# Hybrid transformer block: recurrent mixing, three-branch attention and gated feed-forward

A Trainium2 kernel in Tile, and a series of changes to it. Each change is traced through the code, then its result is given.

The kernel processes 512 tokens of width 1024: it normalises and projects them, runs a chunked recurrent branch with eight chunks of 64, runs attention with compressed and two dense branches, merges both, and ends with a gated feed-forward layer. Weights pass through rotating `raw`, `whi` and `wlo` buffers, where each fp32 operand becomes a high and a low float32r part so that the PE can sum several products in PSUM. PSUM is shared by four "mm" banks, two "a" banks and two "b" banks. The attention loop walks twelve `units`; scores run two units ahead of transposes and values, and `SC` and `CT` hold the compressed probabilities. Data dependencies are derived from the accesses in code order, while `manual_schedule` blocks keep the named engines in the written order and `after` adds edges on one engine.

## The inputs

The reference program's inputs, by name, type and shape:

~~~text
x: float32 [1, 512, 1024]
attn_norm_g: float32 [1, 1024]
w_in: float32 [1, 1024, 5144]
rel_bias: float32 [32, 8]
q_norm_g: float32 [1, 64]
k_norm_g: float32 [1, 64]
cmp_pe_k: float32 [1, 32, 64]
cmp_w1_k: float32 [1, 2048, 256]
cmp_w2_k: float32 [1, 256, 64]
cmp_pe_v: float32 [1, 32, 64]
cmp_w1_v: float32 [1, 2048, 256]
cmp_w2_v: float32 [1, 256, 64]
rwkv_mu: float32 [1, 1792]
rwkv_w0: float32 [1, 512]
rwkv_w2: float32 [1, 64, 512]
rwkv_a0: float32 [1, 512]
rwkv_a2: float32 [1, 64, 512]
rwkv_g2: float32 [1, 128, 512]
rwkv_k_k: float32 [1, 512]
rwkv_k_a: float32 [1, 512]
rwkv_r_k: float32 [1, 8, 64]
rwkv_ln_g: float32 [1, 512]
rwkv_ln_b: float32 [1, 512]
w_proj_a: float32 [1, 512, 1024]
w_proj_b: float32 [1, 512, 1024]
w_out: float32 [1, 1024, 1024]
ffn_norm_g: float32 [1, 1024]
w_up: float32 [1, 1024, 5632]
conv_w: float32 [1, 3, 5632]
conv_b: float32 [1, 5632]
w_down: float32 [1, 2816, 1024]
~~~

## The kernel

This version passes the check below. Parts that the changes do not touch are left out, as marked.

~~~python
import functools
import itertools
import math
from contextlib import ExitStack
import numpy as np
import concourse.bass as bass
import concourse.tile as tile
from concourse import mybir
from concourse._compat import with_exitstack
F32 = mybir.dt.float32
F32R = mybir.dt.float32r
I32 = mybir.dt.int32
AF = mybir.ActivationFunctionType
ALU = mybir.AluOpType
AX = mybir.AxisListType
PSUM = bass.MemoryType.PSUM
DRAM = bass.MemoryType.DRAM
S = 512
D = 1024
NT = S // 128
KT = D // 128
DH = 64
H = 8
NH2 = H // 2
C = 64
NCH = S // C
DFF = 2816
NF = DFF // 128
NFH = NF // 2
NCMP = 31
NEG = -1e30
NGA = 1
NGB = 7
DECAY = math.exp(-0.5)
O_Q, O_KC, O_VC, O_KS, O_VS, O_KW, O_VW, O_GATE, O_RWKV, O_GA, O_GB = (
    0, 512, 640, 768, 896, 1024, 1152, 1280, 1304, 3096, 4120)
W_SW = O_RWKV - O_KS
ROWS = {}
# ... lines 39 to 44 left out
NROWS = _n
NR0 = ROWS["ffn_norm_g"][0]
DBG = {}
# ... lines 48 to 57 left out
    def bucket(n):
        m = np.maximum(n, 1).astype(np.float32)
        ratio = np.log(m / np.float32(16)) / np.float32(math.log(8.0))
        large = np.minimum(16 + (ratio * np.float32(16)).astype(np.int32), 31)
        return np.where(n < 16, n, large)
# ... lines 63 to 69 left out
def hybrid_block(ctx: ExitStack, tc: tile.TileContext, A: dict, out: bass.AP):
    nc = tc.nc
    v, sc, te = nc.vector, nc.scalar, nc.tensor
    NWARM = 15
    def dbg(name, ap):
        if name in DBG:
            nc.sync.dma_start(DBG[name], ap)
    x_in = A["x"][0]
    w_in = A["w_in"][0]
    cp = ctx.enter_context(tc.tile_pool(name="const", bufs=1))
    ps = ctx.enter_context(tc.tile_pool(name="psum", bufs=1, space=PSUM))
    hp = ctx.enter_context(tc.tile_pool(name="hT", bufs=1))
    dp = ctx.enter_context(tc.tile_pool(name="dram", bufs=1, space=DRAM))
    wp = ctx.enter_context(tc.tile_pool(name="w", bufs=1))
    def pool(name, side="left"):
        cm = tc.tile_pool(name=name, bufs=1, side=side)
        return cm, cm.__enter__()
    def close(cm):
        cm.__exit__(None, None, None)
    def bank(tag, bufs, shape=(128, 512)):
        return ps.tile(list(shape), F32, name="ps_" + tag, tag=tag, bufs=bufs)
    def mmb():
        return bank("mm", 4)
    def pa():
        return bank("a", 2)
    def pb():
        return bank("b", 2)
    def mm(o, l, r, start, stop):
        te.matmul(o, lhsT=l, rhs=r, start=start, stop=stop)
    def mm_on(o, l, r, stop):
        te.matmul(o, lhsT=l, rhs=r, start=False, stop=stop, skip_group_check=True)
    def act(o, i, f=AF.Copy, **kw):
        sc.activation(o, i, f, **kw)
    def tt(o, a, b, op):
        v.tensor_tensor(o, a, b, op=op)
    def ts(o, a, s1, s2, op0=ALU.mult, op1=ALU.add):
        if s2 is None:
            v.tensor_scalar(o, a, s1, None, op0=op0)
        else:
            v.tensor_scalar(o, a, s1, s2, op0=op0, op1=op1)
    def stt(o, a, s, b, op0=ALU.mult, op1=ALU.add):
        v.scalar_tensor_tensor(o, a, s, b, op0=op0, op1=op1)
    kc = cp.tile([128, 416], F32, name="kc")
    ident, mask, ones, cmask = kc[:, 0:128], kc[:, 128:256], kc[:, 256:384], kc[:, 384:416]
    prm = cp.tile([128, NROWS], F32, name="prm")
    cw = cp.tile([128, 4, 2 * NF], F32, name="cw")
    xp_cm, xp = pool("x")
    xt = xp.tile([128, NT, D], F32, name="xt")
    eps1 = xp.tile([128, 1], F32, name="eps1")
    v.memset(eps1, 1e-6)
    one = xp.tile([128, 1], F32, name="one")
    v.memset(one, 1.0)
    warm = xp.tile([128, 128], F32, name="warm")
    v.memset(warm, 1.0)
    act(one, one, AF.Sqrt)
    pr0 = xp.tile([8, 128], F32, name="pr0")
# ... lines 126 to 130 left out
    pra = xp.tile([NR0, 128], F32, name="pra")
# ... lines 132 to 137 left out
    ang = cp.tile([128, 8], F32, name="ang")
    def col(name, i=0):
        r0, n = ROWS[name]
        return prm[:, r0 + i:r0 + i + 1]
    def cols(name):
        r0, n = ROWS[name]
        return prm[:, r0:r0 + n]
    def rstd(ap, n, eps=1e-6, tag=""):
        p, w = ap.shape
        m, y = (cp.tile([128, 32], F32, name=k, tag=k + tag, bufs=2)[0:p, 0:w] for k in ("rs_m", "rs_y"))
# ... lines 148 to 153 left out
    def square_sums(ss, h, xt, t, hf):
        cs = slice(512 * hf, 512 * hf + 512)
        act(h[:, cs], xt[:, t, cs], AF.Square, accum_out=ss[:, t, hf:hf + 1])
# ... lines 157 to 159 left out
        def part(k):
            return pts[k % 4][:, 256 * (k // 4):256 * (k // 4) + 256]
# ... lines 162 to 168 left out
    def norm_tiles(pool_):
        return (cp.tile([128, NT, 2], F32, name="ss", tag="ss"),
                [pool_.tile([128, D], F32, name="h", tag="h", bufs=NT) for _ in range(NT)])
    hh = hp.tile([128, KT, S], F32R, name="hh", tag="hh")
    hl = hp.tile([128, KT, S], F32R, name="hl", tag="hl")
    order = [f for i in range(NFH) for f in (i, NFH + i)]
    QUARTERED = {n: ((0 if n % 2 == 0 else 6 if n < 11 else 2), c)
                 for n, c in zip(range(5, 21), (4, 5, 4, 5, 4, 5, 7, 6, 7, 4, 5, 4, 6, 7, 7, 7))}
    def weight_tiles():
        def cols(w, o, kt=KT, eng=v):
            return w[:, o:o + 128], kt, 128, eng
# ... lines 180 to 220 left out
    BASE, SPAN = (3, NFH + 2), 1024
    WSUM = {j: [dp.tile([512, SPAN], F32, name=f"wsum{j}{h}") for h in range(2)] for j in (2, 3, 4)}
    QUARTER_TILES = {"top": ("B11", "B12"), "mid": (2, "B21"), "low": (4, "B22"), "third": (3,)}
    def up_quarter(name, o, n):
        r, c = 512 * (name[1] == "2"), DFF * (name[2] == "1") + o
        return A["w_up"][0][r:r + 512, c:c + n]
    def quarter(name, f):
        if type(name) is str:
            return up_quarter(name, 128 * f, 128)
        h = f >= NFH
        return WSUM[name][h][:, 128 * (f - BASE[h]):128 * (f - BASE[h]) + 128]
# ... lines 232 to 238 left out
    PACE = {**{i: 1 for i in (*range(8, 26), 37, 39, 41, *range(43, 49), 57)},
            **{i: 2 for i in (11, 14, 17, 20, 44, 46)}, **{i: 3 for i in (53, 56)}, **{i: 4 for i in (54, 55)}}
    held = []
    def add_pieces(n=None):
        for o, x in adding[:n]:
            nc.gpsimd.dma_start(o, x, accum_op=ALU.add)
        del adding[:n]
    def pace(load):
        if not held:
            add_pieces()
        for _ in range(PACE.get(next(event), 0)):
            o, x, y = next(pieces)
            copy = nc.sync.dma_start(o, x)
            tc.add_manual_dep(copy.ins, load.ins.name, mybir.DependencyInfo(
# ... lines 253 to 256 left out
    def wload():
# ... lines 258 to 261 left out
        else:
# ... lines 263 to 269 left out
            else:
                raw = wp.tile([128, kt, n], F32, name="raw", tag=f"raw{next(slots) % 3}", bufs=1)
# ... lines 272 to 281 left out
    def wsplit():
        if loads and urgent and loads[0][3] != ():
            with tc.high_priority():
                wsplit_()
        else:
            wsplit_()
    urgent = []
    def wsplit_():
        if loads:
# ... lines 291 to 303 left out
            else:
                hi = wp.tile([128, kt, n], F32R, name="whi", tag="whi", bufs=2)
# ... lines 306 to 309 left out
                lo = wp.tile([128, kt, n], F32R, name="wlo", tag="wlo", bufs=2)
# ... lines 311 to 315 left out
    def lows():
        while behind:
            behind.pop(0)()
    def split_high():
        wload()
        raw, kt, n, eng = loads.pop(0)
        hi = wp.tile([128, kt, n], F32R, name="whi", tag="whi", bufs=2)
        act(hi, raw)
        def low():
            lo = wp.tile([128, kt, n], F32R, name="wlo", tag="wlo", bufs=2)
            eng.tensor_tensor(lo, raw, hi.bitcast(F32), op=ALU.subtract)
            ahead.append((hi, lo))
# ... lines 328 to 341 left out
    ssx = xp.tile([128, NT], F32, name="ssx")
# ... lines 343 to 346 left out
    def rstd1(r):
        m, y, z = (xp.tile([128, 1], F32, name=k, tag=k, bufs=2) for k in ("rx_m", "rx_y", "rx_z"))
# ... lines 349 to 353 left out
    omm = cp.tile([128, 14], F32, name="omm")
    w0h, kah, a0h, oma = (cp.tile([128, 4], F32, name=k) for k in ("w0h", "kah", "a0h", "oma"))
    with tc.manual_schedule(engines={getattr(mybir.EngineType, e) for e in ("PE", "Activation", "DVE", "Pool")}):
# ... lines 357 to 359 left out
        hi = wp.tile([128, KT, 128], F32R, name="whi", tag="whi", bufs=2)
        lo = wp.tile([128, KT, 128], F32R, name="wlo", tag="wlo", bufs=2)
        raw = loads.pop(0)[0]
        def turn(t, k):
            te.transpose(pts[k][:, 128 * t:128 * t + 128], hs[t][:, 128 * k:128 * k + 128], ident)
# ... lines 365 to 405 left out
    close(xp_cm)
    def run(g):
        while True:
            try:
                next(g)
            except StopIteration as e:
                return e.value
# ... lines 413 to 423 left out
    def dense_fm(xh, xl, kt=KT):
        return run(dense_fm_g(xh, xl, kt))
# ... lines 426 to 430 left out
    AR = mp.tile([128, NH2, NCH, 2, C], F32, name="AR", tag="AR")
    AB = abp.tile([128, NCH, NH2, 2, 128], F32, name="AB")
    BKT = rp.tile([128, NCH, NH2, 2, DH], F32, name="BKT")
    UV = rp.tile([128, NCH, NH2, 2, DH], F32, name="UV")
    BO = gp.tile([128, 4, S], F32, name="BO", tag="BO")
    PC = rp.tile([128, NH2, NCH], F32, name="PC")
    sg2 = gp.tile([128, 1024], F32, name="sg2", tag="sg")
    sg, g2 = sg2[:, 0:512], sg2[:, 512:1024]
    scanm = tp.tile([128, NCH, C], F32, name="scanm")
    v.memset(scanm, 1.0)
    v.memset(scanm[:, :, 0:1], 0.0)
    def t2(name, bufs=1, tag=None, dt=F32):
        return tp.tile([128, S], dt, name=name, tag=tag or name, bufs=bufs)
    wa, xw = t2("wa", tag="tv"), t2("xw", tag="vx")
    ws, xsh, xsl = (tp.tile([128, 2, S], F32R, name=k) for k in ("ws", "xsh", "xsl"))
# ... lines 446 to 448 left out
    ones_r = tp.tile([128, 128], F32R, name="ones_r")
    rows2 = tp.tile([88, 3, 128], F32, name="rows2", tag="bh")
    prb, cr = rows2[0:NROWS - NR0, 2], rows2[:, 0:2]
    def shift_mix(p, m, dst):
        mu = col("rwkv_mu", m)
        act(dst, p, AF.Copy, scale=omm[:, m:m + 1])
        return lambda: stt(dst[:, 1:], p[:, :-1], mu, dst[:, 1:])
    def chunks(ap):
        return ap.rearrange("p (c t) -> p c t", t=C)
    def load_late():
# ... lines 459 to 473 left out
    qg8 = cp.tile([128, 1], F32, name="qg8")
# ... lines 475 to 479 left out
        def copies():
            v.tensor_copy(prm[:, NR0:NROWS], pt[:, 0:NROWS - NR0])
            v.tensor_copy(cw.rearrange("p a f -> p (a f)"), pu[:, 0:176])
            ts(qg8, col("q_norm_g"), 0.125, None)
# ... lines 484 to 497 left out
        def go(n):
            for _ in range(n):
                next(steps)
        return o, go
    L = [{} for _ in range(NH2)]
    def ones_column(q):
        L[q]["ep"] = tp.tile([128, NCH, C + 1], F32, name="ep", tag="ep")
        v.memset(L[q]["ep"][:, :, 0:1], 1.0)
    def head_parts(x):
        hi, lo = (t2(k, dt=F32R) for k in ("xhi", "xlo"))
        act(hi, x)
        return hi, lo, lambda: tt(lo, x, hi.bitcast(F32), ALU.subtract)
    def head_sums(hi, lo):
        o = pa()
        mm(o, ones_r, hi, True, False)
        mm(o, ones_r, lo, False, True)
        return o
# ... lines 515 to 521 left out
    def rows_of(r):
        return slice(64 * r, 64 * r + 64), slice(64 - 64 * r, 128 - 64 * r)
    def stacked_weights():
        for r in range(2):
            i, o = rows_of(r)
            act(ws[i, r], wa[i])
            tt(ws[o, r], wa[i], ws[i, r].bitcast(F32), ALU.subtract)
# ... lines 529 to 539 left out
        def copies():
            for r in range(2):
                for cc in range(2):
                    act(UV[64 - 64 * r:128 - 64 * r, cc::2, p, r, :],
                        pt[64 * cc:64 * cc + 64].rearrange("p (c r d) -> p c r d", r=2, d=DH)[:, :, r, :])
# ... lines 545 to 560 left out
        def turned():
            for r in range(2):
                act(BKT[:, :, p, r, :], pt[r].rearrange("p (c j) -> p c j", c=NCH))
# ... lines 564 to 570 left out
    with tc.manual_schedule(engines={getattr(mybir.EngineType, e) for e in ("PE", "Activation", "DVE", "Pool")}):
# ... lines 572 to 591 left out
        for q in range(NH2 + 1):
# ... lines 593 to 631 left out
            v.tensor_tensor_scan(out=cl, data0=scanm.rearrange("p c t -> p (c t)"), data1=cl, initial=0.0,
                                 op0=ALU.mult, op1=ALU.add)
            hi, lo, rest = head_parts(kk)
            rest()
            ep = L[q]["ep"]
            act(ep[:, :, 1:], chunks(cl), AF.Exp)
# ... lines 638 to 661 left out
            turned()
            low_k = split_high()
            stt(AR[:, q, :, 1, :], chunks(rx), 1.0, ep[:, :, 1:], ALU.mult, ALU.mult)
            stt(AR[:, q, :, 0, :], chunks(kk), -1.0, ep[:, :, 0:C], ALU.mult, ALU.mult)
# ... lines 666 to 669 left out
            bh = L[q]["bh"] = tp.tile([128, NCH, 3, C], F32, name="bh", tag="bh")
# ... lines 671 to 680 left out
            stt(tv, rx, col("rwkv_r_k", q), kx, ALU.mult, ALU.mult)
            hi, lo, rest = head_parts(tv)
            if q < NH2 - 1:
                add_pieces(-3)
            go(8)
            vx = L[q]["vx"] = t2("vx")
            mixed_v = shift_mix(vo, 8 + q, vx)
            for _ in masked:
                pass
            if not q:
                copies()
            low_k()
            rest()
        kcp = ko
        given.append(1)
        held.clear()
# ... lines 697 to 701 left out
    spare = sgp.tile([128, 2, 1024], F32R, name="spare", tag="sg0")
    sg1 = sgp.tile([128, 4, S], F32, name="sg1", tag="sg1")
    tp_cm, tp = pool("rinv")
    ABq = [AB.rearrange("p c a r t -> p (c a) r t")[:, :, g, :] for g in range(2)]
    inv = tp.tile([128, 2, 32, 32], F32, name="inv", tag="inv")
# ... lines 707 to 714 left out
    for k in range(31):
        m, n = 31 - k, k + 1
        tm = tp.tile([128, 256], F32, name="Tm", tag="Tm")
        tmv = tm[:, 0:m * n].rearrange("p (t s) -> p t s", s=n)
        stt(tmv, Nn[:, k + 1:, k:k + 1].to_broadcast([128, m, n]), 1.0,
            Tn[:, k:k + 1, 0:n].to_broadcast([128, m, n]), ALU.mult, ALU.mult)
        stt(Tn[:, k + 1:, 0:n], tmv, 1.0, Tn[:, k + 1:, 0:n], ALU.mult, ALU.add)
    def dense_tok_g(n, xh, xl, kt=KT, halves=False, ends=False):
        banks = [mmb() for _ in range(NT)]
        step = 1024 // n
        tiles = [list(range(k0, min(k0 + step, kt))) for k0 in range(0, kt, step)]
        def split_end(parts):
            qs = slice(128 * NT - 128, 128 * NT)
            banks.append(pb())
            for c0, o in ((0, banks[NT - 1][:, 0:256]), (256, banks[NT][:, 0:256])):
                cs = slice(c0, c0 + 256)
                for part in range(2):
                    for ks, w in parts:
                        for i, k in enumerate(ks):
                            mm(o, xh[:, k, qs], w[part][:, i, cs], c0 > 0 and part == 0 and k == parts[0][0][0],
                               part == 1 and k == kt - 1)
                            if part == 0:
                                mm(o, xl[:, k, qs], w[0][:, i, cs], False, False)
        def passes(parts, ts_):
            for part in range(2):
                for ks, w in parts:
                    for i, k in enumerate(ks):
                        for t in ts_:
# ... lines 743 to 750 left out
        for j, ks in enumerate(tiles[:-2]):
            parts = [(ks, wnext(len(ks), n))]
            for ts_ in ([range(2), range(2, NT)] if halves and j == 0 else [range(NT)]):
                yield from passes(parts, ts_)
        last = [(ks, wnext(len(ks), n)) for ks in tiles[-2:]]
        for t in range(NT):
# ... lines 757 to 763 left out
    def dense_tok(*a, **kw):
        return run(dense_tok_g(*a, **kw))
    QK = m2.tile([128, 4096], F32, name="QK", tag="QK")
    qn = QK[:, 0:2048].rearrange("p (t c) -> p t c", t=NT)
    kn = QK[:, 2048:3072].rearrange("p (t b c) -> p t b c", t=NT, b=2)
    Dc = QK[:, 3072:4096].rearrange("p (a g t) -> p a g t", a=2, g=2)
    vt = m2.tile([128, NT, 2, 128], F32, name="vt")
    gts = m2.tile([128, NT, 24], F32, name="gts")
    qss = m2.tile([128, NT, 8], F32, name="qss")
    kss = m2.tile([128, 2, NT, 2], F32, name="kss")
    KC = m2.tile([128, 2, 32], F32, name="KC")
    def heads(ap):
        return ap.rearrange("p (h d) -> p h d", d=DH)
    def windows(a, p):
        for g in range(2):
            for r in range(2):
                act(Dc[64 * r:64 * r + 64, a, g, :], p[64 * g:64 * g + 64, r::2])
    windows(0, kcp)
    urgent.append(1)
    bq = dense_tok(512, hh, hl, halves=True)
    for t in range(NT):
        act(qn[:, t], bq[t])
# ... lines 786 to 790 left out
    nc.gpsimd.memset(rbx[32:33], NEG)
    sc.dma_start(rbx[0:32], A["rel_bias"])
    sc.dma_start(oh, A["onehot"])
    pt = pa()
    vd = dp.tile([8, 16 * 385], F32, name="vd")
    for i in range(2):
        mm(pt[64 * i:64 * i + 8, 0:192], rbx, oh[:, 192 * i:192 * i + 192], True, True)
    for i in range(2):
        vb = QK[64 * i:64 * i + 8, 2560:2752]
        act(vb, pt[64 * i:64 * i + 8, 0:192])
        sc.dma_start(vd.rearrange("h (i m) -> h i m", m=385)[:, :, 192 * i:192 * i + 192],
                     vb[:, None, :].to_broadcast([8, 16, 192]))
    def kv_proj(b, n):
# ... lines 804 to 813 left out
    def norm_keys(b):
        rstd(kss[:, b].rearrange("p t h -> p (t h)"), DH)
        for t in range(NT):
            nc.gpsimd.tensor_tensor(heads(kn[:, t, b]), heads(kn[:, t, b]),
                                    kss[:, b, t, :, None].to_broadcast([128, 2, DH]), op=ALU.mult)
    run(kv_proj(0, 256))
    sg0 = sgp.tile([128, 4, S], F32, name="sg0", tag="sg0")
# ... lines 821 to 829 left out
    def half(g, b):
        return slice(64 * g + 32 * b, 64 * g + 32 * b + 32)
# ... lines 832 to 876 left out
    def compress():
# ... lines 878 to 892 left out
        kcs = cp.tile([32, 2], F32, name="kcs")
# ... lines 894 to 943 left out
    def group_norm(c0, Ys):
        n1 = tp.tile([128, H], F32, name="n1", tag="n1", bufs=2)
# ... lines 946 to 949 left out
        sq = tp.tile([128, H, DH], F32, name="sq", tag="o", bufs=2)
# ... lines 951 to 958 left out
        o = tp.tile([128, NH2, 128], F32, name="o", tag="o", bufs=2)
# ... lines 960 to 986 left out
    BT = ABf[:, 0:H * S].rearrange("p (h n) -> p h n", h=H)
    tb = [ABf[:, S * (H + m):S * (H + m) + S] for m in range(KT)]
    BB = cp.tile([128, 2, 62], F32, name="BB")
    GG = cp.tile([128, 4, NT, 2], F32, name="GG")
    CT = cp.tile([128, 2, 128], F32, name="CT")
    nc.gpsimd.memset(BB[:, :, 37:62], NEG)
    def bias_rows(a):
        o = 127 - 16 * a
        nc.sync.dma_start(BT[16 * a:16 * a + 16, :, 256:512],
                          vd[:, 0:16 * 384].rearrange("h (i m) -> i h m", m=384)[:, :, o:o + 256])
    def compressed_tables():
        pt = mmb()
        bt = BT.rearrange("p (g j e) n -> p g e j n", g=2, j=2)
        gt = gts.rearrange("p q (g j e x) -> p g e x q j", g=2, j=2, e=2)
        for r in range(4):
            rows = slice(32 * r, 32 * r + 32)
            for i in range(4):
                at_ = slice(32 * i, 32 * i + 32)
                mm(pt[rows, 8 * i:8 * i + 8].rearrange("p (q j) -> p q j", j=2), ident[:, at_],
                   gt[:, r // 2, r % 2, 0], True, True)
            mm(pt[rows, 32:66].rearrange("p (j n) -> p j n", j=2), ident[:, 0:32],
               bt[:, r // 2, r % 2, :, 255:512:16], True, True)
        act(GG.rearrange("p i q j -> p (i q j)"), pt[:, 0:32])
        bb = pt[:, 32:66].rearrange("p (j n) -> p j n", j=2)
        act(BB[:, :, 20:37], bb)
        act(BB[:, :, 0:20], bb[:, :, 0:1].to_broadcast([128, 2, 20]))
    def compressed_scores():
        Z = [mmb(), mmb()]
        for j in range(2):
            for r in range(4):
                mm(Z[j][32 * r:32 * r + 32], KC[:, r // 2], qst[:, 4 * (r // 2) + 2 * j + r % 2].bitcast(F32), True, True)
            v.transpose(SC[:, j], Z[j])
    fill = fill_chain()
    def hsl(r, n=64):
        return slice(64 * r, 64 * r + n)
# ... lines 1022 to 1027 left out
    with tc.manual_schedule(engines={mybir.EngineType.PE, mybir.EngineType.SP}):
        M0 = Ys = gn = None
        X = pb()
        x_own(0, X)
        next(fill, None)
        for c in range(NCH):
            Y = pa()
# ... lines 1035 to 1041 left out
            Xs = tp.tile([128, NH2, DH], F32, name="Xs", tag="Xs", bufs=2)
            v.tensor_copy(Xs, X[:, 0:256].rearrange("p (a d) -> p a d", d=DH))
            next(fill, None)
            U = pb()
            if c < NCH - 1:
                X = pb()
            for p in range(NH2):
                for r in range(2):
                    mm(U[hsl(r), 64 * p:64 * p + 64], AB[hsl(r), c, p, r, 0:64], Xs[hsl(r), p], True, True)
                if c < NCH - 1:
                    x_own(c + 1, X, (p,))
# ... lines 1053 to 1055 left out
            if c < NCH - 1:
                Mp = pa()
                for p in range(NH2):
                    for r in range(2):
                        mm(Mp[hsl(r), 64 * p:64 * p + 64], BKT[:, c, p, r, :], UV[:, c, p, r, :], True, True)
                M1 = tp.tile([128, NH2, DH], F32, name="M", tag="M", bufs=2)
                mpv = Mp[:, 0:256].rearrange("p (a d) -> p a d", d=DH)
                pc = PC[:, :, c:c + 1].to_broadcast([128, NH2, DH])
                if M0 is None:
                    tt(M1, mpv, pc, ALU.mult)
# ... lines 1066 to 1072 left out
            if c % 2 == 0:
                Ys = tp.tile([128, H, DH], F32, name="Ys", tag="Ys", bufs=2)
# ... lines 1075 to 1084 left out
            if c == NCH - 1:
                for h0 in range(0, H, 4):
                    act(BT[:, h0:h0 + 4, 0:256], BT[:, h0:h0 + 4, 256:257].to_broadcast([128, 4, 256]))
            next(fill, None)
            if gn is not None and c % 2 == 0:
                run(gn)
                gn = None
    close(rp_cm)
    qk_cm, qk = pool("qk", "right")
    qst = qk.tile([128, H, S], F32R, name="qst")
    KH = qk.tile([128, 2, 2, S], F32R, name="KH")
    KL = qk.tile([128, 2, 2, S], F32R, name="KL")
    def queries(p):
        pt = pa()
        for t in range(NT):
            te.transpose(pt[:, 128 * t:128 * t + 128], qn[:, t, 128 * p:128 * p + 128], ident)
        for r in range(2):
            i, o = slice(64 * r, 64 * r + 64), slice(64 - 64 * r, 128 - 64 * r)
            act(qst[i, 2 * p + r], pt[i], AF.Copy, scale=qg8[i])
            stt(qst[o, 2 * p + r], pt[i], qg8[i], qst[i, 2 * p + r].bitcast(F32), ALU.mult, ALU.subtract)
# ... lines 1105 to 1116 left out
    def after(inst, other):
        tc.add_manual_dep(inst.ins, other.ins.name, mybir.DependencyInfo(
            mybir.DependencyClass.NoSync, mybir.DependencyReason.DATA), reason="order on one engine")
    def ob_parts(t, behind=None):
# ... lines 1121 to 1123 left out
        if behind:
            after(low, behind[-1])
    KTS = {mybir.EngineType.PE}
    with tc.manual_schedule(engines=KTS):
        obT = mp.tile([128, 2, NH2, S], F32R, name="obT", tag="AR")
# ... lines 1129 to 1139 left out
        queries(3)
        next(fill, None)
        next(fill, None)
        run(gn)
        compressed_tables()
        SC = gp.tile([128, 2, 512], F32, name="SC", tag="sg")
        compressed_scores()
        for _ in fill:
            pass
    close(tp_cm)
    at_cm, at = pool("att")
    Vr = at.tile([128, 4, 2, 128], F32, name="Vr")
    CTs = [SC[:, :, 384:512], CT] * 2
    def replicas(i):
        for q in range(4):
            nc.gpsimd.dma_start(Vr[32 * i:32 * i + 32, q], vt[32 * q:32 * q + 32, 0])
# ... lines 1156 to 1179 left out
    def filler(n):
        for _ in range(n):
            next(fill, None)
    oaT = m2.tile([128, 2, NH2, S], F32R, name="oaT", tag="QK")
    ev = [0]
    Ps, PTk, maxima = {}, {}, []
    PTs = hp.tile([128, 8, S], F32, name="PTs", tag="hh")
    Pb = [at.tile([128, 4 * S], F32, name="P0"), gp.tile([128, 4 * S], F32, name="P1", tag="BO")]
    P23 = hp.tile([128, 2, 4 * S], F32, name="P23", tag="hl")
    Pb += [P23[:, 0], P23[:, 1]]
    def evac(pt):
        PT = PTs[:, ev[0] % 8]
# ... lines 1192 to 1197 left out
    def compressed(qt):
        cs = slice(128 * qt, 128 * qt + 128)
        sC = SC[:, :, cs].rearrange("p j (i n) -> p j i n", n=32)
        mx = at.tile([128, 2, 4], F32, name="mx", tag="mx", bufs=2)
        bc = mx[:, :, :, None].to_broadcast([128, 2, 4, 32])
        bb = BB[:, :, None, 30 - 8 * qt:62 - 8 * qt].to_broadcast([128, 2, 4, 32])
        back = [list(x) for x in bb.ap]
        back[2][0] = -2
        first = v.tensor_tensor(sC, sC, bass.AP(tensor=bb.tensor, offset=bb.offset, ap=back), op=ALU.add)
        if maxima:
            after(first, maxima[-1])
        v.tensor_reduce(mx, sC, axis=AX.X, op=ALU.max)
        tt(sC, sC, bc, ALU.subtract)
        act(SC[:, :, cs], SC[:, :, cs], AF.Exp)
        yield
        if qt == 0:
            tt(sC[:, :, 0], sC[:, :, 0], cmask[:, None, :].to_broadcast([128, 2, 32]), ALU.mult)
        first = v.tensor_reduce(mx, sC, axis=AX.X, op=ALU.add)
        if maxima:
            after(first, maxima[-1])
        ts(mx, mx, 1e-30, None, op0=ALU.max)
        v.reciprocal(mx, mx)
        tt(mx, mx, GG[:, :, qt].rearrange("p i j -> p j i"), ALU.mult)
        tt(sC, sC, bc, ALU.mult)
        yield
        for j in range(2):
            after(v.transpose(CTs[qt][:, j], SC[:, j, cs]), maxima[-1])
    def scores(u, n, mid=()):
        qt, g, bs = u
        qs = slice(128 * qt, 128 * qt + 128)
        N = 128 * (qt + 1)
        R = 4 * len(bs)
        P = Pb[units.index(u) % 4][:, 0:R * N].rearrange("p (r n) -> p r n", n=N)
        nm = at.tile([128, 8], F32, name="nm", tag="nm", bufs=2)
        sm = at.tile([128, 8], F32, name="sm", tag="sm", bufs=2)
        per = 4 // (qt + 1)
        nb = R // per
        both = len(bs)
        for i0 in range(0, R, per):
            sp = pa()
            rows = []
            for x in range(0, per, both):
                j = (i0 + x) // both
                h, o = 4 * g + j, sp[:, N * x:N * (x + both)]
                mm(o, qst[:, h, qs], KH[:, bs[0]:bs[-1] + 1, g, 0:N], True, False)
                mm(o, qst[:, h, qs], KL[:, bs[0]:bs[-1] + 1, g, 0:N], False, True)
                rows += [(4 * y + j, h, o[:, N * y:N * y + N]) for y in range(both)]
            for i, h, o in rows:
                maxima.append(v.tensor_tensor_reduce(
                    out=P[:, i], in0=o, in1=BT[:, h, 384 - 128 * qt:512],
                    scale=-1.0, scalar=-NEG, op0=ALU.add, op1=ALU.min, accum_out=nm[:, i:i + 1]))
                act(P[:, i], P[:, i], AF.Exp, scale=-1.0, bias=nm[:, i:i + 1], accum_out=sm[:, i:i + 1])
            ib = i0 // per
            filler(n * (ib + 1) // nb - n * ib // nb)
            if ib < len(mid):
                mid[ib]()
        lows()
        Ps[u] = P, sm
    def scale(u):
        qt, g, bs = u
        P, sm = Ps[u]
        R = 4 * len(bs)
        v.reciprocal(sm[:, 0:R], sm[:, 0:R])
        for x, b in enumerate(bs):
            tt(sm[:, 4 * x:4 * x + 4], sm[:, 4 * x:4 * x + 4], gts[:, qt, 12 * g + 1 + b:12 * g + 12:3], ALU.mult)
        for i in range(R):
            if i % 2 if u in quarters else i % 4 == 3:
                act(P[:, i], P[:, i], AF.Copy, scale=sm[:, i:i + 1])
            else:
                ts(P[:, i], P[:, i], sm[:, i:i + 1], None)
    quarters = {}
    def quarter_turns(u, parts):
        for o in (512 * i for i in parts):
            v.transpose(quarters[u][:, o:o + 512], Ps[u][0].rearrange("p r n -> p (r n)")[:, o:o + 512])
    Oq = []
    def quarter_values(u):
        qt, g, bs = u
        N = 128 * (qt + 1)
        Ps.pop(u)
        if not Oq:
            Oq.extend([Ob, tb3, pb(), pb()])
        T = quarters[u].rearrange("p (b a r n) -> p b r a n", b=2, a=2, n=N)
        def out(i, r):
            return Oq[i][64 * r:64 * r + 64, 64 * g:64 * g + 64].rearrange("p (a n) -> p a n", a=2)
        for b in bs:
            for j in range(N // 32):
                for r in range(2):
                    for i in range(4):
                        qi = slice(32 * i, 32 * i + 32)
                        mm(out(i, r), Vr[qi, j, b, 64 * g:64 * g + 64], T[qi, b, r, :, 32 * j:32 * j + 32],
                           b + j == 0, False)
        for i in range(4):
            for r in range(2):
                mm(out(i, r), vcb[:, 2 * g + r], CTs[0][:, :, 32 * i:32 * i + 32], False, True)
        if g == 1:
            for i in range(4):
                qs = slice(32 * i, 32 * i + 32)
                ov = Oq[i][:, 0:128].rearrange("p (a n) -> p a n", n=32)
                act(oaT[:, 0, :, qs], ov)
                tt(oaT[:, 1, :, qs], ov, oaT[:, 0, :, qs].bitcast(F32), ALU.subtract)
    def turns(u):
        qt, g, bs = u
        P, _ = Ps.pop(u)
        PTk[u] = []
        for x in range(len(bs)):
            for k in range(qt + 1):
                j = len(PTk[u])
                pt = pb() if j < 2 else tb3 if j == 2 else Ob if u == units[0] else db[nd[0] % 2]
                for i in range(4):
                    te.transpose(pt[:, 128 * i:128 * i + 128], P[:, 4 * x + i, 128 * k:128 * k + 128], ident)
                PTk[u].append((bs[x], k, evac(pt)))
    def values(u):
        qt, g, bs = u
        qs = slice(128 * qt, 128 * qt + 128)
        O = Ob[:, 256 * g:256 * g + 256]
        PT = PTk.pop(u)
        for b, k, T in PT:
            for r in range(2):
                mm(O[64 * r:64 * r + 64].rearrange("p (a q) -> p a q", a=2), vt[:, k, b, 64 * g:64 * g + 64],
                   T.rearrange("p (h q) -> p h q", h=4)[:, r::2, :], b == 0 and k == 0, b == 1 and k == qt and len(bs) == 1)
        if bs[0] == 0:
            sCT = CTs[qt]
            for j in range(2):
                for e in range(2):
                    mm(O[64 * e:64 * e + 64, 128 * j:128 * j + 128], vcb[:, 2 * g + e], sCT[:, j],
                       False, j == 1 and len(bs) == 2)
        if bs[-1] == 1:
            ov = O.rearrange("p (a q) -> p a q", a=2)
            act(oaT[:, 0, 2 * g:2 * g + 2, qs], ov)
            tt(oaT[:, 1, 2 * g:2 * g + 2, qs], ov, oaT[:, 0, 2 * g:2 * g + 2, qs].bitcast(F32), ALU.subtract)
    units = [(qt, g, (b,)) for qt in (3, 2) for g in range(2) for b in range(2)]
    units += [(qt, g, (0, 1)) for qt in (1, 0) for g in range(2)]
    PTq = PTs.rearrange("p a s -> p (a s)")
    quarters.update({units[10]: PTq[:, 2048:3072], units[11]: PTq[:, 3072:4096]})
    nfill = [5, 5, 6, 6, 7, 8, 10, 10, 10, 9, 9, 6]
    hold.append(None)
    with tc.manual_schedule(engines=KTS):
        parts = [compressed(qt) for qt in range(NT)]
        next(parts[3])
        next(parts[3])
        scores(units[0], 12, [lambda: None, functools.partial(ob_parts, NT - 1, maxima)])
        scale(units[0])
        scores(units[1], 12)
        for i, u in enumerate(units):
            if u not in quarters:
                turns(u)
            if i < 4:
                replicas(i)
            if i < 8:
                mid = [lambda: None, functools.partial(scale, units[i + 1])]
                if i == 0:
                    mid.insert(1, functools.partial(run, parts[3]))
                scores(units[i + 2], nfill[i], mid)
            elif i == 8:
                scores(units[10], nfill[i], [lambda: None, functools.partial(scale, units[9])])
                scale(units[10])
            elif i == 9:
                scores(units[11], nfill[i], [functools.partial(quarter_turns, units[10], (0, 1))])
                scale(units[11])
            else:
                filler(nfill[i])
            if u in quarters:
                quarter_values(u)
            else:
                values(u)
            if i < 9:
                next(parts[2 - i // 3], None)
            quarter_turns(units[11], (0, 1) if i == 9 else ())
        filler(100)
    hold.clear()
# ... lines 1368 to 1372 left out
    mpad = me.tile([128, 48], F32, name="mpad")
    v.memset(mpad, 0.0)
    mTl = me.tile([128, KT, S], F32R, name="mTl")
    mTh = mp.tile([128, KT, S], F32R, name="mTh", tag="AR")
    for m in range(KT):
        cs = slice(128 * m, 128 * m + 128)
        pA = dense_fm(oaT[:, 0], oaT[:, 1], 4)
        ta = me.tile([128, S], F32, name="ta", tag="ta", bufs=2)
# ... lines 1381 to 1387 left out
    hh = h2p.tile([128, KT, S], F32R, name="hh2")
    hl = h2p.tile([128, KT, S], F32R, name="hl2")
    hpad = h2p.tile([128, 32], F32, name="hpad")
    v.memset(hpad, 0.0)
    xr_cm, xr = pool("x1", "right")
    x1 = xr.tile([128, NT, D], F32, name="x1")
    sc.dma_start(x1, x_in.rearrange("(t p) d -> p t d", p=128))
    nt_cm, ntp = pool("nt")
    ss, hs = norm_tiles(ntp)
    Wh = hp.tile([128, KT, 512], F32R, name="Wh", tag="hh")
    Wl = hp.tile([128, KT, 512], F32R, name="Wl", tag="hl")
    x1d = dp.tile([2, 128, NT, 512], F32, name="x1d")
    ssr = ntp.tile([128, NT], F32, name="ssr")
    gn2 = cols("ffn_norm_g")
    def add(t, hf, bank_):
        cs = slice(512 * hf, 512 * hf + 512)
        tt(x1[:, t, cs], x1[:, t, cs], bank_, ALU.add)
        square_sums(ss, hs[t], x1, t, hf)
        if hf:
            for half in range(2):
                nc.sync.dma_start(x1d[half, :, t], x1[:, t, 512 * half:512 * half + 512])
    def norm2(pair):
        t = 2 * pair
# ... lines 1411 to 1426 left out
    with tc.manual_schedule(engines=KTS):
# ... lines 1428 to 1443 left out
        for pair in range(2):
            cs = slice(256 * pair, 256 * pair + 256)
            if pair:
                pair_transposes(gn2, hh, hl, hs, 1)
            for k in range(KT):
                for (hi, _), p in zip(tiles, lead):
                    mm(p[:, cs], hi[:, k], hh[:, k, cs], pair == 0 and k == 0, False)
                    mm(p[:, cs], hi[:, k], hl[:, k, cs], False, False)
            for (_, lo), p in zip(tiles, lead):
                for k in range(KT):
                    mm(p[:, cs], lo[:, k], hh[:, k, cs], False, pair == 1 and k == KT - 1)
    wload()
    wsplit()
# ... lines 1457 to 1463 left out
    hB = hp.tile([128, 4096], F32, name="hB", tag="hl")
    s4 = hB[:, 0:256 * NFH].rearrange("p (k n) -> p k n", k=NFH)
    tmp = hB[:, 256 * NFH:256 * (NFH + 3)].rearrange("p (k n) -> p k n", k=3)
    split = [fp.tile([128, 2, NFH, 256], F32R, name=f"s{j}", tag=f"s{j}") for j in range(4)]
    right = fp.tile([128, NFH, 512], F32, name="right", tag="right")
    def conv(p, f, c):
        act(c, p, AF.Identity, scale=cw[:, 2, f:f + 1], bias=cw[:, 3, f:f + 1])
        stt(c[:, 1:], p[:, :-1], cw[:, 1, f:f + 1], c[:, 1:])
        stt(c[:, 2:], p[:, :-2], cw[:, 0, f:f + 1], c[:, 2:])
        return c
    TS = hp.tile([128, 2, 4, 2, 256], F32R, name="TS", tag="hh")
    def sum_parts(j, kh):
        if kh:
            return TS[:, 0, j], TS[:, 1, j]
        return split[j][:, 0, NFH - 2:NFH], split[j][:, 1, NFH - 2:NFH]
    def token_sums():
        for kh in range(2):
            def total(o, K, i):
                ks, ns = slice(4 * K + 2 * kh, 4 * K + 2 * kh + 2), slice(256 * i, 256 * i + 256)
                tt(o, hh[:, ks, ns].bitcast(F32), hl[:, ks, ns].bitcast(F32), ALU.add)
# ... lines 1484 to 1507 left out
    def halves(hi, lo, x):
        act(hi, x)
        tt(lo, x, hi.bitcast(F32), ALU.subtract)
    def two_quarters():
        return [wp.tile([128, 2, 4, 128], F32R, name=k, tag=k, bufs=2) for k in ("whi", "wlo")]
    def by_quarter(w):
        return w.rearrange("p (q k) n -> p q k n", q=2)
    def first_quarters(top, mid, low, third):
        hi, lo = two_quarters()
        halves(hi, lo, by_quarter(top))
        return mid, low, third, (hi, lo)
    def quartered():
        mid, low, third, (h0, l0) = ahead.pop(0)
        G, V, W = mmb(), mmb(), pa()[:, 0:256]
        act(V[:, 0:256], kc[:, 0:256], AF.Copy, scale=0.0)
        U = hB[:, 256 * (NFH + 3):256 * (NFH + 5)]
# ... lines 1524 to 1573 left out
    CH = [(0, 2), (2, 2), (4, 2), (6, 2), (8, 1), (9, 2)]
    def places():
        yield from (0, 1, 2, 3)
        while True:
            yield from (0, 1, 2, 4, 5, 3)
# ... lines 1579 to 1587 left out
    def load_next():
# ... lines 1589 to 1596 left out
        if i < 3:
            raw = wp.tile([128, n, 512], F32, name="raw", tag=f"raw{(start[0] + i) % 3}", bufs=1)
# ... lines 1599 to 1605 left out
    def parts(x, n):
        if next(turns3) % 3 < 2:
            hi = wp.tile([128, n, 512], F32R, name="whi", tag="whi", bufs=2)
            lo = wp.tile([128, n, 512], F32R, name="wlo", tag="wlo", bufs=2)
        else:
            hi, lo = (dn.tile([128, 1024 + p_], F32R, name=k, tag=k)[:, 0:512 * n].rearrange("p (k n) -> p k n", k=n)
# ... lines 1612 to 1636 left out
    def halves_of(hi, lo, x):
        act(hi, x)
        tt(lo, x, hi.bitcast(F32), ALU.subtract)
        return hi, lo
# ... lines 1641 to 1650 left out
    def prepare():
        k = len(ready)
        j, c, n = items[k]
        while k != 1 and len(summed) < min(k + 2, len(items)):
            difference()
        ready.append((parts(summed[k], n), operand(j, c, n)))
        if k == 1:
            difference()
    def spare_half(c, n):
        halves_of(split[0][:, 0, c:c + n], split[0][:, 1, c:c + n], right[:, c:c + n, 0:256])
# ... lines 1661 to 1664 left out
    kept = dp.tile([128, 8, 512], F32, name="kept")
    def column(i):
        return right[:, i]
# ... lines 1668 to 1674 left out
    for n_, f in enumerate(order):
        if n_ == last + 1:
            nc.sync.dma_start(right[:, 0:4], kept[:, 0:4])
        two = quartered() if n_ in QUARTERED else lead if n_ == 0 else None
        gate, value = buffers(n_)
# ... lines 1680 to 1690 left out
        if n_ % 2 == 0:
            tt(cv, cv, cg, ALU.mult)
            left = cv
            if n_ == last:
                hA = hp.tile([128, 4096], F32, name="hA", tag="hh")
                while waiting:
                    sums(*waiting.pop(0))
        else:
# ... lines 1699 to 1704 left out
            if i < 8:
                nc.gpsimd.dma_start(kept[:, i], right[:, i])
    nc.sync.dma_start(right[:, 4:7], kept[:, 4:7])
    close(h2_cm)
    dn_cm, dn = pool("down", "right")
    T2.append(dn.tile([128, NFH, 512], F32, name="T2"))
    BX, BY, BZ = [pa(), pa()], [pb(), pb()], [mmb(), mmb()]
    pbank = {1: BX, 2: BX, 5: BY, 3: BY, 6: BZ, 7: BZ, 4: BZ}
    def add_out(t, hf, x, cs=slice(0, 512), queue=None):
        o = X1[0][:, hf, t, cs]
        tt(o, o, x, ALU.add)
        if queue:
            queue.dma_start(out[0][128 * t:128 * t + 128, 512 * hf + cs.start:512 * hf + cs.stop], o)
    def product(k):
        j, c, n = items[k]
# ... lines 1720 to 1723 left out
        for i in range(2):
            qs = slice(128 * i, 128 * i + 128)
            pieces = [(b[i], slice(0, 512), opens)]
            if tail and i == 1:
                rest = pb()
                pieces = [(b[i][:, 0:256], slice(0, 256), False), (rest[:, 0:256], slice(256, 512), True)]
            for o, cs, st in pieces:
                go = mm if not again or (tail and cs.start) else lambda o, l, r, start, stop: mm_on(o, l, r, stop)
                for x in range(n):
                    go(o, sh[:, x, qs], th[:, x, cs], st and x == 0, False)
                    go(o, sl[:, x, qs], th[:, x, cs], False, False)
                for x in range(n):
                    go(o, sh[:, x, qs], tl[:, x, cs], False, ends and x == n - 1)
        if not ends:
            return
# ... lines 1739 to 1742 left out
        elif j == 6:
# ... lines 1744 to 1746 left out
            Sb.append(fp.tile([128, 5, 2, 512], F32R, name="Sb", tag="s2"))
        elif j == 5:
            XP = fp.tile([128, 10, 512], F32, name="XP", tag="s1")
# ... lines 1750 to 1754 left out
        elif j == 7:
            for i in range(2):
                add_out(2 + i, 1, b[i], queue=nc.gpsimd)
        elif j == 3:
            for i in range(2):
                add_out(i, 1, b[i], queue=nc.gpsimd)
        elif j == 2:
            for i in range(2):
                add_out(i, 0, b[i], queue=nc.sync)
        else:
            add_out(2, 0, b[0], queue=nc.sync)
            add_out(3, 0, b[1][:, 0:256], slice(0, 256), nc.sync)
            add_out(3, 0, b[1][:, 256:512], slice(256, 512))
            add_out(3, 0, rest[:, 0:256], slice(256, 512), sc)
    ev = []
    AHEAD = 2
    with tc.manual_schedule(engines=KTS | {mybir.EngineType.DVE, mybir.EngineType.Activation}):
        for k in range(len(items)):
# ... lines 1773 to 1776 left out
            if k == 8:
                sums(*waiting.pop())
                nc.sync.dma_start(right[:, 7], kept[:, 7])
            if k >= 2:
                j, c, n = items[k - 2]
# ... lines 1782 to 1786 left out
            if items[k][0] == 3 and items[k][1] == 0:
                for hf in (1, 0):
                    nc.sync.dma_start(X1[0][:, hf], x1d[hf])
            if items[k][0] == 3 and items[k][1] == CH[2][0]:
                for i in range(2):
                    add_out(2 + i, 1, ev[1][:, i])
    close(dn_cm)
    close(fp_cm)
_INS = ['x', 'attn_norm_g', 'w_in', 'rel_bias', 'q_norm_g', 'k_norm_g', 'cmp_pe_k', 'cmp_w1_k', 'cmp_w2_k',
# ... lines 1796 to 1798 left out
def kernel(**inputs):
# ... lines 1800 to 1806 left out
    for n, a in given.items():
        arrays[f"in_{n}_dram"] = a
        aps[n] = nc.dram_tensor(f"in_{n}_dram", a.shape, mybir.dt.from_np(a.dtype), kind="ExternalInput").ap()
    o = nc.dram_tensor("out_0_dram", (1, S, D), F32, kind="ExternalOutput").ap()
# ... lines 1811 to 1815 left out
~~~

## The check

Each version is built for the chip and then run in the instruction-level simulator with its race detector on. The run must end, and the outputs must be finite and agree with the reference within bounds. A version can fail by a data race (a PSUM bank conflict among them), a semaphore race, a deadlock, NaN or inf, wrong values, a read of memory that it has not written, or a refusal by the build. The simulator fills memory that was never written with NaN and refuses most reads of bytes that still belong to an earlier tile. Tile gives a tile its slot at its first write; tiles of one tag take their slots in the order in which the code first writes them, while other ready work may be reordered; a deadlock over slots is found when the kernel is built.

## Change 1, to the kernel above

This one passes the check and is taken as given; some later changes start from it.

~~~diff
--- before.py
+++ after.py
@@ -1140,8 +1140,8 @@
         queries(3)
         next(fill, None)
         next(fill, None)
+        compressed_tables()
         run(gn)
-        compressed_tables()
         SC = gp.tile([128, 2, 512], F32, name="SC", tag="sg")
         compressed_scores()
         for _ in fill:
@@ -1149,7 +1149,7 @@
     close(tp_cm)
     at_cm, at = pool("att")
     Vr = at.tile([128, 4, 2, 128], F32, name="Vr")
-    CTs = [SC[:, :, 384:512], CT] * 2
+    CTs = [SC[:, :, 384:512], CT, CT, CT]
     def replicas(i):
         for q in range(4):
             nc.gpsimd.dma_start(Vr[32 * i:32 * i + 32, q], vt[32 * q:32 * q + 32, 0])
@@ -1200,28 +1200,22 @@
         sC = SC[:, :, cs].rearrange("p j (i n) -> p j i n", n=32)
         mx = at.tile([128, 2, 4], F32, name="mx", tag="mx", bufs=2)
         bc = mx[:, :, :, None].to_broadcast([128, 2, 4, 32])
-        bb = BB[:, :, None, 30 - 8 * qt:62 - 8 * qt].to_broadcast([128, 2, 4, 32])
-        back = [list(x) for x in bb.ap]
-        back[2][0] = -2
-        first = v.tensor_tensor(sC, sC, bass.AP(tensor=bb.tensor, offset=bb.offset, ap=back), op=ALU.add)
-        if maxima:
-            after(first, maxima[-1])
+        for i in range(4):
+            o = 30 - 8 * qt - 2 * i
+            tt(sC[:, :, i], sC[:, :, i], BB[:, :, o:o + 32], ALU.add)
         v.tensor_reduce(mx, sC, axis=AX.X, op=ALU.max)
         tt(sC, sC, bc, ALU.subtract)
         act(SC[:, :, cs], SC[:, :, cs], AF.Exp)
-        yield
         if qt == 0:
             tt(sC[:, :, 0], sC[:, :, 0], cmask[:, None, :].to_broadcast([128, 2, 32]), ALU.mult)
-        first = v.tensor_reduce(mx, sC, axis=AX.X, op=ALU.add)
-        if maxima:
-            after(first, maxima[-1])
+        v.tensor_reduce(mx, sC, axis=AX.X, op=ALU.add)
         ts(mx, mx, 1e-30, None, op0=ALU.max)
         v.reciprocal(mx, mx)
         tt(mx, mx, GG[:, :, qt].rearrange("p i j -> p j i"), ALU.mult)
         tt(sC, sC, bc, ALU.mult)
-        yield
+    def compressed_t(qt):
         for j in range(2):
-            after(v.transpose(CTs[qt][:, j], SC[:, j, cs]), maxima[-1])
+            v.transpose(CTs[qt][:, j], SC[:, j, 128 * qt:128 * qt + 128])
     def scores(u, n, mid=()):
         qt, g, bs = u
         qs = slice(128 * qt, 128 * qt + 128)
@@ -1332,21 +1326,21 @@
     nfill = [5, 5, 6, 6, 7, 8, 10, 10, 10, 9, 9, 6]
     hold.append(None)
     with tc.manual_schedule(engines=KTS):
-        parts = [compressed(qt) for qt in range(NT)]
-        next(parts[3])
-        next(parts[3])
+        compressed(3)
         scores(units[0], 12, [lambda: None, functools.partial(ob_parts, NT - 1, maxima)])
         scale(units[0])
         scores(units[1], 12)
         for i, u in enumerate(units):
             if u not in quarters:
                 turns(u)
+            if i in (4, 8, 9):
+                compressed_t({4: 2, 8: 1, 9: 0}[i])
             if i < 4:
                 replicas(i)
             if i < 8:
                 mid = [lambda: None, functools.partial(scale, units[i + 1])]
                 if i == 0:
-                    mid.insert(1, functools.partial(run, parts[3]))
+                    mid.insert(1, functools.partial(compressed_t, 3))
                 scores(units[i + 2], nfill[i], mid)
             elif i == 8:
                 scores(units[10], nfill[i], [lambda: None, functools.partial(scale, units[9])])
@@ -1356,12 +1350,12 @@
                 scale(units[11])
             else:
                 filler(nfill[i])
+            if i in (1, 5, 7):
+                compressed({1: 2, 5: 1, 7: 0}[i])
             if u in quarters:
                 quarter_values(u)
             else:
                 values(u)
-            if i < 9:
-                next(parts[2 - i // 3], None)
             quarter_turns(units[11], (0, 1) if i == 9 else ())
         filler(100)
     hold.clear()
~~~

## Change 2, to the kernel above

This one passes the check and is taken as given; a later change starts from it.

~~~diff
--- before.py
+++ after.py
@@ -687,10 +687,10 @@
             mixed_v = shift_mix(vo, 8 + q, vx)
             for _ in masked:
                 pass
+            low_k()
+            rest()
             if not q:
                 copies()
-            low_k()
-            rest()
         kcp = ko
         given.append(1)
         held.clear()
@@ -1726,7 +1726,7 @@
             pieces = [(b[i], slice(0, 512), opens)]
             if tail and i == 1:
                 rest = pb()
-                pieces = [(b[i][:, 0:256], slice(0, 256), False), (rest[:, 0:256], slice(256, 512), True)]
+                pieces = [(b[i][:, 0:384], slice(0, 384), False), (rest[:, 0:128], slice(384, 512), True)]
             for o, cs, st in pieces:
                 go = mm if not again or (tail and cs.start) else lambda o, l, r, start, stop: mm_on(o, l, r, stop)
                 for x in range(n):
@@ -1763,9 +1763,9 @@
                 add_out(i, 0, b[i], queue=nc.sync)
         else:
             add_out(2, 0, b[0], queue=nc.sync)
-            add_out(3, 0, b[1][:, 0:256], slice(0, 256), nc.sync)
-            add_out(3, 0, b[1][:, 256:512], slice(256, 512))
-            add_out(3, 0, rest[:, 0:256], slice(256, 512), sc)
+            add_out(3, 0, b[1][:, 384:512], slice(384, 512))
+            add_out(3, 0, b[1][:, 0:384], slice(0, 384), nc.sync)
+            add_out(3, 0, rest[:, 0:128], slice(384, 512), sc)
     ev = []
     AHEAD = 2
     with tc.manual_schedule(engines=KTS | {mybir.EngineType.DVE, mybir.EngineType.Activation}):
~~~

## Change 3, on top of change 1

~~~diff
--- before.py
+++ after.py
@@ -1206,9 +1206,12 @@
         v.tensor_reduce(mx, sC, axis=AX.X, op=ALU.max)
         tt(sC, sC, bc, ALU.subtract)
         act(SC[:, :, cs], SC[:, :, cs], AF.Exp)
+        yield
         if qt == 0:
             tt(sC[:, :, 0], sC[:, :, 0], cmask[:, None, :].to_broadcast([128, 2, 32]), ALU.mult)
-        v.tensor_reduce(mx, sC, axis=AX.X, op=ALU.add)
+        first = v.tensor_reduce(mx, sC, axis=AX.X, op=ALU.add)
+        if maxima:
+            after(first, maxima[-1])
         ts(mx, mx, 1e-30, None, op0=ALU.max)
         v.reciprocal(mx, mx)
         tt(mx, mx, GG[:, :, qt].rearrange("p i j -> p j i"), ALU.mult)
~~~

This change puts a `yield` after the exponential in `compressed` and orders the following `tensor_reduce` behind `maxima[-1]`, leaving the call sites as they are. Two things are to be checked: whether each call of `compressed` issues all its instructions before `compressed_t` reads that slice of `SC`, and whether the edge to `maxima[-1]` agrees with the other dependencies on the vector engine.

The `yield` turns `compressed` into a generator function: a call only builds a generator object, and no line of the body runs until something advances it. The call sites of the version it starts from are bare statements, `compressed(3)` before the loop and `compressed({1: 2, 5: 1, 7: 0}[i])` inside it. Each drops its object at once, so for all four query tiles there is no bias from `BB`, no maximum, no `AF.Exp`, no sum and no factor from `GG`.

`compressed_t` is still a plain function and runs at its four places. The slices of `SC` that it transposes hold what `v.transpose(SC[:, j], Z[j])` left in `compressed_scores`: raw scores. These bytes are written, so nothing is NaN, and `values` and `quarter_values` multiply `vcb` by raw scores in place of gated probabilities for all 512 rows.

The call `after(first, maxima[-1])` lies behind the `yield`, in the body that never runs. No edge is created, so the vector engine's order has no conflict, and the finished outputs are wrong through the missing softmax.

Verdict: it gives wrong values.

Result: the version gave wrong values.

~~~text
output 0 (1, 512, 1024): relative error 2.661e+02 (under 2e-2 is asked for); farthest at (0, 503, 291): 2455.504638671875 for 1.2451276779174805
~~~

## Change 4, on top of change 1

~~~diff
--- before.py
+++ after.py
@@ -1200,9 +1200,12 @@
         sC = SC[:, :, cs].rearrange("p j (i n) -> p j i n", n=32)
         mx = at.tile([128, 2, 4], F32, name="mx", tag="mx", bufs=2)
         bc = mx[:, :, :, None].to_broadcast([128, 2, 4, 32])
-        for i in range(4):
-            o = 30 - 8 * qt - 2 * i
-            tt(sC[:, :, i], sC[:, :, i], BB[:, :, o:o + 32], ALU.add)
+        bb = BB[:, :, None, 30 - 8 * qt:62 - 8 * qt].to_broadcast([128, 2, 4, 32])
+        back = [list(x) for x in bb.ap]
+        back[2][0] = -2
+        first = v.tensor_tensor(sC, sC, bass.AP(tensor=bb.tensor, offset=bb.offset, ap=back), op=ALU.add)
+        if maxima:
+            after(first, maxima[-1])
         v.tensor_reduce(mx, sC, axis=AX.X, op=ALU.max)
         tt(sC, sC, bc, ALU.subtract)
         act(SC[:, :, cs], SC[:, :, cs], AF.Exp)
~~~

This change replaces the four bias adds in `compressed` with one `tensor_tensor` over a hand-built pattern of step -2 on `BB`, ordered behind `maxima[-1]` when `maxima` is not empty. Two things are to be checked: whether `back` addresses the same `BB` columns as the four slices for every `qt`, and whether the edge to `maxima[-1]` closes no cycle with the moved `compressed` calls.

`bb` starts at column `30 - 8 * qt` of `BB`, with dims for the partition, `j`, a broadcast of 4 with step 0, and 32 columns with step 1. `back[2][0] = -2` changes only the broadcast step, so index `i` starts at `30 - 8 * qt - 2 * i`, which is `o` in the four slices. Over all tiles the starts run from 0 (`qt` 3, `i` 3) to 30 (`qt` 0, `i` 0) and the last column is 61 of 62. The partition stays in dim 0 and the step is an element step along the row, as the Trainium skill's page "SBUF — State Buffer" requires.

`compressed(3)` runs before any `scores`, so `maxima` is empty and no edge is added. At `i` 1, 5 and 7 the last entry comes from `scores` of `units[3]`, `units[7]` and `units[9]`, called earlier in the same trip. Those reductions read a score bank and `BT` and write `P` and `nm`; none needs `SC` or `mx`. The buffers `Pb[3]` and `Pb[1]` that the later two reuse were read out by `turns` at `i` 3 and 5. Every edge points back to earlier code, so no circle closes.

Verdict: it passes the check.

Result: the version passed the check.

## Change 5, on top of change 1

~~~diff
--- before.py
+++ after.py
@@ -1282,7 +1282,8 @@
                            b + j == 0, False)
         for i in range(4):
             for r in range(2):
-                mm(out(i, r), vcb[:, 2 * g + r], CTs[0][:, :, 32 * i:32 * i + 32], False, True)
+                ke = slice(64 * g + 32 * r, 64 * g + 32 * r + 32)
+                mm(out(i, r), vcb[ke, 2 * g + r], CTs[0][ke, :, 32 * i:32 * i + 32], False, True)
         if g == 1:
             for i in range(4):
                 qs = slice(32 * i, 32 * i + 32)
~~~

This change restricts the compressed-value matmuls in `quarter_values` from all 128 partitions of `vcb` and `CTs[0]` to the 32 partitions in `ke`. Two things are to be checked: whether the rows in `ke` hold every contribution that `vcb[:, 2 * g + r]` makes to `out(i, r)`, and whether 32-row matmuls at those start partitions may accumulate into the open groups in `Oq`.

`compressed_scores` writes `Z[j][32 * r:32 * r + 32]` for head `4 * (r // 2) + 2 * j + r % 2`, and the two block transposes keep each head inside its 32 partitions. The probabilities of the heads of group `g` and parity `r` therefore lie in partitions `64 * g + 32 * r` onward, which are the rows of `ke`. The first place raises no objection.

In the loop above, `out(i, r)` is accumulated from `Vr[qi, ...]` with `qi` starting at `32 * i`: a 32-row, 64-column tile on row tile `i`. The new matmul on the same `out(i, r)` starts at row `64 * g + 32 * r`. For `g` 0, `i` 0, `r` 0 both start at row 0. For `i` 0, `r` 1 the earlier one starts at row 0 and the new one at row 32, and both write partitions 64 to 127 of bank `Oq[0]`, 64 columns each.

Only PE program order stands between them, and different row tiles of one tiling mode run concurrently. The Trainium skill's page "PSUM — Partial Sum Buffer" counts two such writes to one bank and quadrant as a collision.

Verdict: it fails with a data race.

Result: the version failed with a data race.

~~~text
PsumBankConflict: PSUM bank conflict (core 0): PE WRITE(ps_mm_3471) and the earlier PE WRITE(ps_mm_3471) both use PSUM bank 2, partitions 64-95, and nothing orders them: the earlier instruction is PE instruction #2388 and engine PE is only synchronized with PE instructions through #2318. PSUM collision: two Tensor Engine matmuls from different row tiles (stationary operands at SBUF partitions 0 and 32, tiling mode 32x64) write the same PSUM bank quadrant (partitions 64-127 and 64-127) without ordering. The PE array runs different row tiles of one tiling mode concurrently; on trn2 this is NRT error 1004 (PSUM_COLLISION) at 4 or more fp32 columns per matmul and silently wrong sums at 1-2 columns. Order the two with a semaphore wait, or put them on different banks. (neuron-cc's scheduler fences such pairs, in a pass concourse does not run; Tile serializes the accesses to each PSUM bank.)
[cut]
~~~

## Change 6, to the kernel above

~~~diff
--- before.py
+++ after.py
@@ -1140,8 +1140,8 @@
         queries(3)
         next(fill, None)
         next(fill, None)
+        compressed_tables()
         run(gn)
-        compressed_tables()
         SC = gp.tile([128, 2, 512], F32, name="SC", tag="sg")
         compressed_scores()
         for _ in fill:
@@ -1356,12 +1356,12 @@
                 scale(units[11])
             else:
                 filler(nfill[i])
+            if i in (1, 5, 7):
+                compressed({1: 2, 5: 1, 7: 0}[i])
             if u in quarters:
                 quarter_values(u)
             else:
                 values(u)
-            if i < 9:
-                next(parts[2 - i // 3], None)
             quarter_turns(units[11], (0, 1) if i == 9 else ())
         filler(100)
     hold.clear()
~~~

This change runs `compressed_tables()` before `run(gn)` and replaces the stepwise `next(parts[2 - i // 3], None)` with calls of `compressed` at `i` equal to 1, 5 and 7. Two things are to be checked: whether `compressed_tables` finds `BT`, `gts` and its bank ready at the earlier point, and whether the instructions of `compressed` for query tiles 2, 1 and 0 are issued before `CTs[qt]` is read.

`compressed_tables` reads `BT[..., 255:512:16]` and `gts` and writes one "mm" bank. Column 255 of `BT` is filled by the `act` at `c == NCH - 1`, ahead of both calls, and the move crosses only `run(gn)`, the group norm over `Ys`. The bank's readers are the `act` calls into `GG` and `BB` that follow at once. This place holds.

`compressed` contains `yield`, so a call builds a generator and runs nothing. `compressed({1: 2, 5: 1, 7: 0}[i])` discards that object at each of the three trips, and the removed `next(parts[2 - i // 3], None)` was the only printed line that advanced `parts[2]`, `parts[1]` and `parts[0]`. Only `parts[3]` runs, by two `next` calls and `functools.partial(run, parts[3])`.

`CTs[2]` and `CTs[0]` are `SC[:, :, 384:512]`, which holds tile 3's probabilities before their transpose; `CTs[1]` is `CT`, which holds tile 3's transposed ones. `values` at `i` 4, 6, 8 and 9 and `quarter_values` at 10 and 11 multiply `vcb` by these. The bytes are finite, but query rows 0 to 383 get compressed sums made from tile 3's probabilities, for tiles 0 and 2 without the transpose.

Verdict: it gives wrong values.

Result: the version gave wrong values.

~~~text
output 0 (1, 512, 1024): relative error 2.185e-01 (under 2e-2 is asked for); farthest at (0, 21, 255): -2.0159378051757812 for 0.13925457000732422
~~~

## Change 7, on top of change 2

~~~diff
--- before.py
+++ after.py
@@ -687,10 +687,10 @@
             mixed_v = shift_mix(vo, 8 + q, vx)
             for _ in masked:
                 pass
+            if not q:
+                copies()
             low_k()
             rest()
-            if not q:
-                copies()
         kcp = ko
         given.append(1)
         held.clear()
@@ -1726,7 +1726,7 @@
             pieces = [(b[i], slice(0, 512), opens)]
             if tail and i == 1:
                 rest = pb()
-                pieces = [(b[i][:, 0:384], slice(0, 384), False), (rest[:, 0:128], slice(384, 512), True)]
+                pieces = [(b[i][:, 0:256], slice(0, 256), False), (rest[:, 0:256], slice(256, 512), True)]
             for o, cs, st in pieces:
                 go = mm if not again or (tail and cs.start) else lambda o, l, r, start, stop: mm_on(o, l, r, stop)
                 for x in range(n):
~~~

This change calls `copies()` before `low_k()` and `rest()` again, and sets the tail split in `pieces` back to column 256, leaving the `add_out` calls as they are. Two things are to be checked: whether `copies()` at that point has its inputs in `pt` and `pu` complete, and whether the columns that `add_out` takes from `b[1]` and `rest` match those that `pieces` writes.

`low_k()` works on `raw`, `hi` and `lo` of a weight, and `rest()` on the two parts of `tv`. Neither writes `pt` or `pu`, so `copies()` finds the same contents ahead of these two calls as behind them, and it still stands after `for _ in masked`. The first place holds.

In the tail, `pieces` for `i == 1` sends the last partial sums of columns 0 to 255 to `b[1][:, 0:256]` and those of columns 256 to 511 to `rest[:, 0:256]`. The `add_out` calls that the version it starts from has are kept. They take `b[1][:, 384:512]` for columns 384 to 511, `b[1][:, 0:384]` for 0 to 383, and `rest[:, 0:128]` for 384 to 511.

Column 256 + n of the tail sits in `rest` column n. Columns 256 to 383 are stored from `b[1]` without their tail sums. Columns 384 to 511 receive `rest[:, 0:128]`, the tail of columns 256 to 383, and `rest[:, 128:256]`, their own tail, is never read. All bytes read are written and finite, so columns 256 to 511 of the fourth token tile come out as wrong sums.

Verdict: it gives wrong values.

Result: the version gave wrong values.

~~~text
output 0 (1, 512, 1024): relative error 9.271e-02 (under 2e-2 is asked for); farthest at (0, 387, 422): 3.4789741039276123 for 0.18766149878501892
~~~

## Change 8, to the kernel above

~~~diff
--- before.py
+++ after.py
@@ -1356,12 +1356,12 @@
                 scale(units[11])
             else:
                 filler(nfill[i])
+            if i in (1, 5, 7):
+                run(compressed({1: 2, 5: 1, 7: 0}[i]))
             if u in quarters:
                 quarter_values(u)
             else:
                 values(u)
-            if i < 9:
-                next(parts[2 - i // 3], None)
             quarter_turns(units[11], (0, 1) if i == 9 else ())
         filler(100)
     hold.clear()
~~~

This change replaces the stepwise `next(parts[2 - i // 3], None)` with `run(compressed(...))` for query tiles 2, 1 and 0 at `i` equal to 1, 5 and 7, before the values step. Two things are to be checked: whether every read of `CTs[2]` precedes the transposes of query tile 0 into `SC[:, :, 384:512]`, and whether every read of `CTs[3]` precedes those of query tile 1 into `CT`.

`CTs` alternates, so tiles 0 and 2 use `SC[:, :, 384:512]` and tiles 1 and 3 use `CT`. `run` advances a generator to its end, so each `run(compressed(...))` does the bias, the softmax and both transposes at one spot. At `i` 1, tile 2 is transposed into the `SC` slice; `parts[3]` had read that slice into `CT` at `i` 0, inside `scores(units[2], ...)`. `values` reads `CTs[2]` for `units[4]` and `units[6]`, at `i` 4 and 6. Tile 0 overwrites the slice at `i` 7, after both, and `units[7]` has `bs` of `(1,)`, so its `values` does not read `CTs`. `quarter_values` reads tile 0 at 10 and 11.

`CT` holds tile 3 from `i` 0, and `values` reads `CTs[3]` for `units[0]` and `units[2]`, at `i` 0 and 2. Tile 1 is transposed into `CT` at `i` 5 and read at 8 and 9. The `after` edges of these three calls point to reductions of `scores(units[3])`, `scores(units[7])` and `scores(units[9])`, called earlier in the same trips and needing nothing from `SC`, so they add no circle.

Verdict: it passes the check.

Result: the version passed the check.
